# A change to a kernel

A Trainium2 kernel in Tile. Each change is traced through the code before it is run; then its result is given, and at the end why.

## The inputs

From the reference program:

~~~python
D_MODEL = 2048
BATCH = 1
SEQ = 256
DEPTH = 2
N_MIXERS = 4
ROPE_THETA = 500000.0
ROT_FRACTION = 4
NORM_EPS = 1e-6
NEG_INF = -1e30
Q_BLOCK = 128
MOBA_HEADS = D_MODEL // 128
MOBA_HEAD_DIM = 128
MOBA_BLOCK = 256
MOBA_TOPK = 3
MOBA_Q_CHUNK = 32
MLA_HEADS = D_MODEL // 128
MLA_Q_RANK = D_MODEL // 4
MLA_KV_RANK = D_MODEL // 4
MLA_NOPE_DIM = 128
MLA_ROPE_DIM = 64
MLA_V_DIM = 128
SWA_HEADS = D_MODEL // 64
SWA_KV_HEADS = SWA_HEADS // 8
SWA_HEAD_DIM = 64
SWA_WINDOW = 128
DIFF_HEADS = D_MODEL // 256
DIFF_HEAD_DIM = 128
D_FF = ((8 * D_MODEL // 3 + 255) // 256) * 256
CONV_WIDTH = 3
kernel_name = 'hybrid_moba_mla_swa_diff_convffn'
F32 = jnp.float32
~~~

The reference program's inputs, by name, type and shape:

~~~text
x: float32 [1, 256, 2048]
attn_norm: float32 [2, 2048]
ffn_norm: float32 [2, 2048]
moba_wq: float32 [1, 2048, 2048]
moba_wk: float32 [1, 2048, 2048]
moba_wv: float32 [1, 2048, 2048]
moba_gq: float32 [1, 128]
moba_gk: float32 [1, 128]
moba_wo: float32 [1, 2048, 2048]
mla_wq_a: float32 [1, 2048, 512]
mla_g_qa: float32 [1, 512]
mla_wq_b: float32 [1, 512, 3072]
mla_wkv_a: float32 [1, 2048, 576]
mla_g_kva: float32 [1, 512]
mla_wkv_b: float32 [1, 512, 4096]
mla_g_qn: float32 [1, 128]
mla_g_kn: float32 [1, 128]
mla_g_qr: float32 [1, 64]
mla_g_kr: float32 [1, 64]
mla_wo: float32 [1, 2048, 2048]
swa_wq: float32 [0, 2048, 2048]
swa_wk: float32 [0, 2048, 256]
swa_wv: float32 [0, 2048, 256]
swa_gq: float32 [0, 64]
swa_gk: float32 [0, 64]
swa_sinks: float32 [0, 32]
swa_wo: float32 [0, 2048, 2048]
diff_wq: float32 [0, 2048, 2048]
diff_wk: float32 [0, 2048, 2048]
diff_wv: float32 [0, 2048, 2048]
diff_gq: float32 [0, 128]
diff_gk: float32 [0, 128]
diff_lq1: float32 [0, 128]
diff_lk1: float32 [0, 128]
diff_lq2: float32 [0, 128]
diff_lk2: float32 [0, 128]
diff_g_sub: float32 [0, 256]
diff_wo: float32 [0, 2048, 2048]
ffn_w_gate: float32 [2, 2048, 5632]
ffn_w_up: float32 [2, 2048, 5632]
ffn_conv_w: float32 [2, 3, 5632]
ffn_conv_b: float32 [2, 5632]
ffn_w_down: float32 [2, 5632, 2048]
~~~

## The kernel

This version passes the check below. Parts that the changes do not touch are left out, as marked.

~~~python
import math
from contextlib import ExitStack
import numpy as np
import concourse.bass as bass
import concourse.tile as tile
from concourse import mybir
from concourse._compat import with_exitstack
F32 = mybir.dt.float32
F32R = mybir.dt.float32r
BF16 = mybir.dt.bfloat16
AF = mybir.ActivationFunctionType
ALU = mybir.AluOpType
PSUM = bass.MemoryType.PSUM
P = 128
S = 256
D = 2048
NT = S // P
KD = D // P
H = 16
DFF = 5632
NF = DFF // P
EPS = 1e-6
NEG = -1e30
MOBA_SCALE = 128 ** -0.5
MLA_SCALE = 192 ** -0.5
KVN = 288
C_AN, C_FN, C_GQA, C_GKVA, C_GQN, C_GKN, C_CW = 0, 32, 64, 68, 72, 73, 74
C_CB = C_CW + 6 * NF
C_END = C_CB + 2 * NF
T_MC, T_MS, T_LC, T_LS = 0, 64, 128, 256
T_END = 384
G_Q, G_K, G_QR, G_KR = 0, 128, 256, 320
G_END = 384
AHEAD_UNITS = 3
PAIRS = 3
AHEAD_PIECES = 4
WO_OPEN = 8
def halves(o):
    return o.rearrange("p (t s) -> p t s", t=2)
def woven(o):
    return o.rearrange("p t s -> p s t")
def unwoven(o):
    return o.rearrange("p (s t) -> p t s", t=2)
MLA_WEIGHTS = {"k": "mla_wkn", "q": "mla_wqn", "v": "mla_wv", "r": "mla_wqr"}
MLA_ORDER = [
# ... lines 46 to 48 left out
class Stream:
    def __init__(self, nc, raw_pool, part_pool, units, by_two):
        self.by_two = by_two
        self.nc, self.raw_pool, self.part_pool = nc, raw_pool, part_pool
        self.units = units
        self.pieces = [(u, i, n) for u, (_, k, n) in enumerate(units) for i in range(k)]
        self.raw, self.parts = {}, {}
        self.loaded = self.split_to = 0
    def load(self, upto):
        while self.loaded < min(upto, len(self.units)):
            u = self.loaded
            src, k, n = self.units[u]
            t = self.raw_pool.tile([P, 4 * 512], F32, name="raw")
            self.nc.sync.dma_start(t[:, : k * n], src)
            self.raw[u] = t
            self.loaded += 1
    def begin(self, load_x):
        ends = (2, 2, 3, 4, 6, 6, 8, 8, 10, 10, 13, 16)
        load_x(0, 1)
        at = 1
        for u in range(AHEAD_UNITS):
            src, k, n = self.units[u]
            self.raw[u] = t = self.raw_pool.tile([P, 4 * 512], F32, name="raw")
            for i in range(k):
                queue = self.nc.scalar if u == i == 0 else self.nc.sync
                queue.dma_start(t[:, i * n : (i + 1) * n], src[:, i * n : (i + 1) * n])
                end = ends[u * k + i]
                if end > at:
                    load_x(at, end)
                    at = end
        self.loaded = AHEAD_UNITS
    def split(self, upto):
        while self.split_to < min(upto, len(self.pieces)):
# ... lines 82 to 85 left out
            if i % 2 == 0:
                self.pair = [
                    self.part_pool.tile([P, 2 * 512], F32R, name=name) for name in ("whi", "wlo")
# ... lines 89 to 102 left out
            self.split_to += k
    def take(self, i):
        return self.parts.pop(i)
@with_exitstack
def trunk(ctx: ExitStack, tc: tile.TileContext, a, out):
    nc = tc.nc
    const = ctx.enter_context(tc.tile_pool(name="const", bufs=1))
    keep = ctx.enter_context(tc.tile_pool(name="keep", bufs=1))
    raw_pool = ctx.enter_context(tc.tile_pool(name="raw", bufs=AHEAD_UNITS))
    part_pool = ctx.enter_context(tc.tile_pool(name="parts", bufs=PAIRS))
    small = ctx.enter_context(tc.tile_pool(name="small", bufs=4))
    ps_acc = ctx.enter_context(tc.tile_pool(name="ps_acc", bufs=4, space=PSUM))
    ps_tp = ctx.enter_context(tc.tile_pool(name="ps_tp", bufs=2, space=PSUM))
    ps_sc = ctx.enter_context(tc.tile_pool(name="ps_sc", bufs=2, space=PSUM))
    ctx.enter_context(tc.manual_schedule())
    mm = nc.tensor.matmul
    def units_of(name, n=512):
        w = a[name]
        return [(w[u], w.shape[2] // n, n) for u in range(w.shape[0])]
    def grouped(name, per, g):
        return units_of(name)[g * per : (g + 1) * per]
# ... lines 124 to 132 left out
    for kind, g in MLA_ORDER:
# ... lines 134 to 138 left out
    def by_two(i):
        return 24 <= i < 4 * 48 or 4 * 196 <= i < 4 * 222
    ws = Stream(nc, raw_pool, part_pool, units, by_two)
    att = ExitStack()
    att_pool = att.enter_context(tc.tile_pool(name="att", bufs=2))
    xT = keep.tile([P, KD, S], F32, name="xT")
    par = const.tile([P, C_END], F32, name="par")
    ones = const.tile([P, 1], F32, name="ones")
    nc.gpsimd.memset(ones, 1.0)
    zeros = const.tile([P, 512], BF16, name="zeros")
    nc.vector.memset(zeros, 0.0)
    idle = ps_sc.tile([P, 512], F32, name="sc")
    for _ in range(10):
        mm(idle, zeros[:, :P], zeros, start=True, stop=True)
    warm = const.tile([P, 1], F32, name="warm")
    nc.scalar.activation(warm, ones, AF.Square)
    nc.sync.dma_start(par[:, :C_CW], a["par"][:, :C_CW])
    ws.begin(lambda j0, j1: nc.sync.dma_start(xT[:, j0:j1, :], a["xT"][:, j0:j1, :]))
    tab = const.tile([P, T_END], F32, name="tab")
    gains = const.tile([P, G_END], F32, name="gains")
    head_gain = const.tile([P, 2], F32, name="head_gain")
    turned_tab = const.tile([P, 2, 2 * NT, 32], F32, name="turned_tab")
    def load_constants():
        nc.sync.dma_start(par[:, C_CW:], a["par"][:, C_CW:])
        nc.sync.dma_start(tab, a["tab"])
        for off, name in (
            (G_Q, "moba_gq"), (G_K, "moba_gk"), (G_QR, "mla_g_qr"), (G_KR, "mla_g_kr"),
        ):
            src = a[name]
            n = src.shape[1]
            nc.sync.dma_start(
                gains[:, off : off + n],
                bass.AP(tensor=src.tensor, offset=src.offset, ap=[[0, P], [1, n]]),
            )
        for i, name in enumerate(("moba_gq", "moba_gk")):
            src = a[name]
            nc.sync.dma_start(
                head_gain[:, i : i + 1],
                bass.AP(tensor=src.tensor, offset=src.offset, ap=[[1, P], [1, 1]]),
            )
    def gained(dst, c, sn, rot, off):
        g = gains[:, off : off + rot]
        hf = rot // 2
        def over(s):
            return s[:, None, :].to_broadcast([P, NT, s.shape[1]])
        tc_ = tab[:, c : c + NT * rot].rearrange("p (t r) -> p t r", t=NT)
        ts_ = tab[:, sn : sn + NT * rot].rearrange("p (t r) -> p t r", t=NT)
        nc.vector.tensor_tensor(dst[:, :NT], tc_, over(g), op=ALU.mult)
        nc.vector.tensor_tensor(dst[:, NT:, :hf], ts_[:, :, :hf], over(g[:, hf:]), op=ALU.mult)
        nc.vector.tensor_tensor(dst[:, NT:, hf:], ts_[:, :, hf:], over(g[:, :hf]), op=ALU.mult)
    def moba_gains():
        nc.gpsimd.memset(head_gain[:32, :], 1.0)
        for i, off in enumerate((G_Q, G_K)):
            gained(turned_tab[:, i], T_MC, T_MS, 32, off)
    ident = const.tile([P, P], F32, name="ident")
    nc.gpsimd.memset(ident, 0.0)
# ... lines 195 to 198 left out
    mhalf = const.tile([P, 16], F32, name="mhalf")
    nc.gpsimd.memset(mhalf, -0.5)
    mask = const.tile([P, 3 * P], F32, name="mask")
# ... lines 202 to 209 left out
    def at(q, f, *args):
        side.setdefault(q, []).append((f, args))
    def first(q, f, *args):
        ahead.setdefault(q, []).append((f, args))
    def add(f, *args):
        quanta.append((f, args))
        return len(quanta) - 1
    def tok_major(state, lhs, kt, k_last, t_hi, t_lo, n):
        if kt == 0:
            state["acc"] = [ps_acc.tile([P, 512], F32, name="acc") for _ in range(NT)]
        src = lhs()
        def product(t, part):
            w = halves(t_lo if part == 1 else t_hi)[:, :, : n // 2]
            mm(
                state["acc"][t][:, :n], src[:, kt, t, int(part == 2)], woven(w),
                start=kt == 0 and part == 0, stop=kt == k_last and part == 2,
            )
# ... lines 227 to 232 left out
    def open_bank(state):
        state["acc"] = ps_acc.tile([P, 512], F32, name="acc")
    def feat_major(state, rhs, k0, k_last, first, t_hi, t_lo, n, half=0):
        if first and half == 0 and "acc" not in state:
            open_bank(state)
        src = rhs()
        o = state["acc"][:, half * S : (half + 1) * S]
        for k in range(n // P):
            kt = k0 + k
            w_hi, w_lo = t_hi[:, k * P : (k + 1) * P], t_lo[:, k * P : (k + 1) * P]
            hi, lo = (woven(src[:, kt, :, part]) for part in range(2))
            mm(o, w_hi, hi, start=first and k == 0, stop=False, skip_group_check=True)
            mm(o, w_hi, lo, start=False, stop=False, skip_group_check=True)
            mm(o, w_lo, hi, start=False, stop=kt == k_last, skip_group_check=True)
# ... lines 247 to 249 left out
        src = rhs()
# ... lines 251 to 262 left out
    class Norm:
        def __init__(self, gain_col, spread):
            self.gain_col, self.spread = gain_col, spread
            self.h, self.sq, self.kept = None, {}, None
        def high(self, j):
            if self.h is None:
                t = keep.tile([P, KD * 2 * S], F32R, name="h")
                self.h = t.rearrange("p (k t a s) -> p k t a s", k=KD, t=NT, a=2)
            g = par[:, self.gain_col + j : self.gain_col + j + 1]
            nc.scalar.activation(self.h[:, j, :, 0], halves(xT[:, j, :]), AF.Copy, scale=g)
        def low(self, j):
            g = par[:, self.gain_col + j : self.gain_col + j + 1]
            hi, lo = self.h[:, j, :, 0], self.h[:, j, :, 1]
            nc.vector.scalar_tensor_tensor(
                lo, halves(xT[:, j, :]), g, hi.bitcast(F32), op0=ALU.mult, op1=ALU.subtract
            )
        def scaled(self, j):
            self.high(j)
            self.low(j)
        def square(self, j):
            if j == 0:
                self.acc = small.tile([P, S], F32, name="nacc", bufs=1)
                nc.scalar.activation(self.acc, xT[:, j, :], AF.Square)
            else:
                self.sq[j] = small.tile([P, S], F32, name="nsq", bufs=3)
                nc.scalar.activation(self.sq[j], xT[:, j, :], AF.Square)
        def total(self, j):
            if j:
                nc.vector.tensor_tensor(self.acc, self.acc, self.sq.pop(j), op=ALU.add)
        def squares4(self, i):
            t = att_pool.tile([P, 4, S], F32, name=f"sq4{min(i, 1)}", bufs=1)
            nc.scalar.activation(t, xT[:, 4 * i : 4 * i + 4, :], AF.Square)
            if i == 0:
                self.acc4 = t
            self.sq4 = t
        def total4(self, i):
            if i < 4:
                nc.vector.tensor_tensor(self.acc4, self.acc4, self.sq4, op=ALU.add)
                return
            self.acc = small.tile([P, S], F32, name="nacc", bufs=1)
            nc.vector.tensor_reduce(
                out=self.acc, in_=self.acc4.rearrange("p k s -> p s k"), op=ALU.add,
                axis=mybir.AxisListType.X,
            )
        def plan(self, q, j):
            at(q, self.high, j)
            at(q, self.square, j)
            at(q + 1, self.low, j)
            at(q + 1, self.total, j)
        def now(self, j):
            self.high(j)
            self.square(j)
            self.low(j)
            self.total(j)
        def sums(self):
            self.rstd = column_rstd(self.acc, 1.0 / D, self.kept)
        def rows(self):
            self.rstd_b = spread_rows(self.rstd) if self.spread else None
    def column_rstd(acc, inv_n, kept=None):
        st = ps_tp.tile([P, 512], F32, name="tp")
        for t in range(NT):
            mm(st[:, t : t + 1], acc[:, t * P : (t + 1) * P], ones, start=True, stop=True)
        ms = small.tile([P, NT], F32, name="ms")
        nc.vector.tensor_scalar(ms, st[:, :NT], inv_n, EPS, op0=ALU.mult, op1=ALU.add)
        r = small.tile([P, NT], F32, name="rstd")
        nc.gpsimd.tensor_tensor(r, ms, mhalf[:, :NT], op=ALU.pow)
        if kept is not None:
            for f, o in kept:
                nc.vector.tensor_scalar(o, ms, EPS / (f * f), None, op0=ALU.mult)
        return r
    def spread_rows(r):
        pb = ps_tp.tile([P, 512], F32, name="tp")
        for t in range(NT):
            nc.tensor.transpose(
                pb[:, t * P : (t + 1) * P], r[:, t : t + 1].to_broadcast([P, P]), ident
            )
        rb = small.tile([P, S], F32, name="rstd_b", bufs=1)
        nc.scalar.copy(rb, pb[:, :S])
        return rb
    def residual(state, j, half):
        x = halves(xT[:, j, :])
        for i in range(2) if half is None else (half,):
            acc = unwoven(state["acc"][:, i * S : (i + 1) * S])
            nc.vector.tensor_tensor(x, x, acc, op=ALU.add)
    def store(j):
        nc.sync.dma_start(out[:, j, :], xT[:, j, :])
    class Heads:
        def __init__(self, state, n_heads, dh, tabs, scale, gain, factor=1.0, eps=None):
            self.eps = eps
            self.state, self.n, self.dh = state, n_heads, dh
            self.tabs, self.scale, self.gain, self.factor = tabs, scale, gain, factor
        def evac(self):
            n, dh = self.n, self.dh
            if dh == P:
                self.x = att_pool.tile([P, NT, n, dh], F32, name="qk", bufs=2)
            else:
                x = env["room"][:, 28:32].rearrange("p k s -> p (k s)")
                self.x = x.rearrange("p (t n d) -> p t n d", t=NT, n=n)
            for t in range(NT):
                dst = halves(self.x[:, t].rearrange("p n d -> p (n d)"))
                src = unwoven(self.state["acc"][t][:, : n * dh])
                if self.scale is None:
                    nc.scalar.copy(dst, src)
                else:
                    nc.scalar.activation(dst, src, AF.Copy, scale=self.scale()[:, t : t + 1])
        def squares(self):
            self.sq = att_pool.tile([P, NT * self.n, self.dh], F32, name="sq", tag="ro1", bufs=1)
            nc.scalar.activation(self.sq, self.x.rearrange("p t n d -> p (t n) d"), AF.Square)
        def squared(self):
            n = NT * self.n
            self.ms = small.tile([P, 16], F32, name="hms")[:, :n]
            nc.vector.tensor_reduce(
                out=self.ms, in_=self.sq, op=ALU.add, axis=mybir.AxisListType.X
            )
        def sums(self):
# ... lines 378 to 391 left out
            self.r = small.tile([P, 16], F32, name="hr" if self.dh == P else "rr")[:, :n]
            nc.gpsimd.tensor_tensor(self.r, self.ms, mhalf[:, :n], op=ALU.pow)
        def inverse(self):
            n = NT * self.n
            self.inv = small.tile([P, 16], F32, name="hinv", bufs=2)[:, :n]
            nc.vector.reciprocal(self.inv, self.r)
        def over(self, other, i0):
            r = self.r.rearrange("p (t n) -> p t n", t=NT)
            o = other.inv.rearrange("p (t n) -> p t n", t=NT)[:, :, i0 : i0 + self.n]
            nc.vector.tensor_tensor(r, r, o, op=ALU.mult)
        def scaled(self):
            n = NT * self.n
            x = self.x.rearrange("p t n d -> p (t n) d")
            nc.vector.tensor_tensor(
                x, x, self.r[:, :, None].to_broadcast([P, n, self.dh]), op=ALU.mult
            )
        def rotate(self, stage):
# ... lines 409 to 413 left out
            def over(s):
                return s[:, :, None, :].to_broadcast([P, NT, n, s.shape[2]])
            ct, st = tab_[:, :NT], tab_[:, NT:]
            if stage == 0:
                self.rot_parts = [
                    att_pool.tile([P, NT, n, rot], F32, name=name, bufs=1) for name in ("ro1", "ro2")
# ... lines 420 to 431 left out
        def turned(self, pair, i0):
            tp = ps_tp.tile([P, 512], F32, name="tp")
            flat = self.x.rearrange("p t n d -> p t (n d)")
            for i in range(2):
                for t in range(NT):
                    c = (i0 + i) * P
                    nc.tensor.transpose(
                        tp[:, (i * NT + t) * P : (i * NT + t + 1) * P], flat[:, t, c : c + P], ident
                    )
            pair["tp"] = tp
        def turned_out(self, dst, tp, i0):
            o = dst[:, i0 : i0 + 2, :].rearrange("p a s -> p (a s)")
            nc.scalar.activation(o, tp, AF.Copy, scale=self.gain())
    def three(o, w_hi, w_lo, m_hi, m_lo, start, stop):
        mm(o, w_hi, m_hi, start=start, stop=False)
        mm(o, w_hi, m_lo, start=False, stop=False)
        mm(o, w_lo, m_hi, start=False, stop=stop)
    class Head:
        def __init__(self, h, qT, kT, v, i, oT, scale, rope=None, parts=False):
            self.h, self.qT, self.kT, self.v, self.i = h, qT, kT, v, i
            self.oT, self.scale, self.rope, self.parts = oT, scale, rope, parts
        def factor(self):
            heads, i = self.scale
            return heads().r.rearrange("p (t n) -> p t n", t=NT)[:, :, i]
        def scores(self):
            sc = ps_sc.tile([P, 512], F32, name="sc")
            qT, kT, i = self.qT(), self.kT(), self.i
            if self.parts:
                (q0, q1), (k0, k) = qT, kT
                mm(sc[:, :P], q0[:, i], k0[:, i], start=True, stop=True)
                three(sc[:, P : 3 * P], q1[:, 0, i], q1[:, 1, i], k[:, 0, i], k[:, 1, i], True, True)
            else:
                qr0, qr1, kr0, kr = self.rope()
# ... lines 465 to 469 left out
        def biased(self):
            self.s = att_pool.tile([P, 3 * P], F32, name="s", bufs=3)
            self.st = small.tile([P, 8], F32, name="sst")
            for c, n, k in ((0, P, 0), (P, S, 1)):
                nc.vector.tensor_tensor_reduce(
                    out=self.s[:, c : c + n], in0=self.sc[:, c : c + n], in1=mask[:, c : c + n],
                    scale=1.0, scalar=-3e38, op0=ALU.add, op1=ALU.max,
                    accum_out=self.st[:, k : k + 1],
                )
            nc.vector.scalar_tensor_tensor(
                self.st[:, 2:4], self.st[:, 0:2], -1.0, self.factor(), op0=ALU.mult, op1=ALU.mult
            )
        def exps(self):
            for c, n, k in ((0, P, 0), (P, S, 1)):
                nc.scalar.activation(
                    self.s[:, c : c + n], self.s[:, c : c + n], AF.Exp,
                    bias=self.st[:, 2 + k : 3 + k], scale=self.factor()[:, k : k + 1],
                    accum_out=self.st[:, 4 + k : 5 + k],
                )
        def normal(self):
            nc.vector.reciprocal(self.st[:, 6:8], self.st[:, 4:6])
            for c, n, k in ((0, P, 0), (P, S, 1)):
                nc.vector.tensor_scalar(
                    self.s[:, c : c + n], self.s[:, c : c + n], self.st[:, 6 + k : 7 + k], None,
                    op0=ALU.mult,
                )
        def turn(self):
            tp = ps_tp.tile([P, 512], F32, name="tp")
            for c in range(3):
                nc.tensor.transpose(tp[:, c * P : (c + 1) * P], self.s[:, c * P : (c + 1) * P], ident)
            self.tp = tp
        def turned(self):
            if not self.parts:
                self.pT = att_pool.tile([P, 3 * P], F32, name="pT", bufs=2)
                nc.scalar.copy(self.pT, self.tp[:, : 3 * P])
                return
            self.pT = att_pool.tile([P, 2, S], F32R, name="pT", bufs=2)
            self.pT1 = att_pool.tile([P, P], F32, name="pT1", bufs=2)
            hi, lo = self.pT[:, 0], self.pT[:, 1]
            nc.scalar.copy(hi, self.tp[:, :S])
            nc.scalar.copy(self.pT1, self.tp[:, S : 3 * P])
            nc.vector.tensor_tensor(lo, self.tp[:, :S], hi.bitcast(F32), op=ALU.subtract)
        def values(self):
            o = ps_sc.tile([P, 512], F32, name="sc")
            v = self.v()
            vs = slice(self.i * P, (self.i + 1) * P)
            if self.parts:
                v0, v1 = v
                three(o[:, :S], v0[:, 0, vs], v0[:, 1, vs], self.pT[:, 0], self.pT[:, 1], True, False)
                mm(o[:, P:S], v1[:, vs], self.pT1, start=False, stop=True)
            else:
                mm(o[:, :S], v[:, 0, vs], self.pT[:, :S], start=True, stop=False)
                mm(o[:, P:S], v[:, 1, vs], self.pT[:, S:], start=False, stop=True)
            self.o = o
        def parted(self):
            oT = self.oT()
            hi, lo = oT[:, self.h, :, 0], oT[:, self.h, :, 1]
            o = halves(self.o[:, :S])
            nc.scalar.copy(hi, o)
            nc.vector.tensor_tensor(lo, o, hi.bitcast(F32), op=ALU.subtract)
        def plan(self, q, q_values):
            at(q, self.scores)
            at(q + 1, self.biased)
            at(q + 2, self.exps)
            at(q + 3, self.normal)
            at(q + 6, self.turn)
            at(q + 7, self.turned)
            at(q_values, self.values)
            at(q_values + 1, self.parted)
    n1 = Norm(C_AN, False)
    env = {}
    def moba_tiles(g):
        if g == 0:
            env["oT"] = att_pool.tile([P, H, NT, 2, P], F32R, name="oT", bufs=1)
        env["qT", g] = (
            att_pool.tile([P, 4, P], F32, name="q0", bufs=1),
            att_pool.tile([P, 2, 4, P], F32R, name="q1", bufs=1),
        )
        env["kT", g] = (
            att_pool.tile([P, 4, P], F32, name="k0", bufs=1),
            att_pool.tile([P, 2, 4, S], F32R, name="k", bufs=1),
        )
        env["v", g] = (
            att_pool.tile([P, 2, 512], F32R, name="v"), att_pool.tile([P, 512], F32, name="v1"),
        )
    def whole(o, src, gain):
        if gain is None:
            nc.scalar.copy(o, src)
        else:
            nc.scalar.activation(o, src, AF.Copy, scale=gain)
    def low_part(hi, lo, src, gain):
        if gain is None:
            nc.vector.tensor_tensor(lo, src, hi.bitcast(F32), op=ALU.subtract)
        else:
            nc.vector.scalar_tensor_tensor(
                lo, src, gain, hi.bitcast(F32), op0=ALU.mult, op1=ALU.subtract
            )
    def in_parts(hi, lo, src, gain):
        whole(hi, src, gain)
        low_part(hi, lo, src, gain)
    def queries_out(dst, tp, i0, gain):
        q0, q1 = dst
        src = tp.rearrange("p (a t s) -> p a t s", a=2, t=NT)
        hi, lo = q1[:, 0, i0 : i0 + 2], q1[:, 1, i0 : i0 + 2]
        whole(hi, src[:, :, 1], gain)
        whole(q0[:, i0 : i0 + 2], src[:, :, 0], gain)
        low_part(hi, lo, src[:, :, 1], gain)
    def keys_out(dst, tp, i0, gain):
        k0, k = dst
        src = tp.rearrange("p (a s) -> p a s", a=2)
        hi, lo = k[:, 0, i0 : i0 + 2], k[:, 1, i0 : i0 + 2]
        whole(hi, src, gain)
        whole(k0[:, i0 : i0 + 2], src[:, :, :P], gain)
        low_part(hi, lo, src, gain)
    def evac_parts(state, key, scale):
        v0, v1 = env[key]
        hi, lo = halves(v0[:, 0]), halves(v0[:, 1])
        first_, second = (unwoven(state["acc"][t][:, :512]) for t in range(NT))
        r = scale()
        nc.scalar.activation(hi, first_, AF.Copy, scale=r[:, 0:1])
        nc.vector.scalar_tensor_tensor(
            lo, first_, r[:, 0:1], hi.bitcast(F32), op0=ALU.mult, op1=ALU.subtract
        )
        nc.scalar.activation(halves(v1), second, AF.Copy, scale=r[:, 1:2])
    def evac_values(state, key, scale):
        for t in range(NT):
            dst, src = halves(env[key][:, t, :]), unwoven(state["acc"][t][:, :512])
            if scale is None:
                nc.scalar.copy(dst, src)
            else:
                nc.scalar.activation(dst, src, AF.Copy, scale=scale()[:, t : t + 1])
    def plan_turns(q, hs, out):
        for i0 in (0, 2):
            pair = {}
            at(q + i0 // 2, hs.turned, pair, i0)
            at(q + i0 // 2 + 1, lambda p=pair, i0=i0: out(p["tp"], i0))
    at(-1, n1.scaled, 0)
    eps_qk = const.tile([P, 2, NT], F32, name="eps_qk")
    n1.kept = [(MOBA_SCALE, eps_qk[:, 0]), (1.0, eps_qk[:, 1])]
    at(9, load_constants)
    at(17, moba_gains)
    for g in range(4):
        for kind in "qkv":
            state = {"first": g == 0 and kind == "q"}
            for kt in range(KD):
                q = add(tok_major, state, lambda: n1.h, kt, KD - 1)
                if g == 0 and kind == "q" and kt + 1 < KD:
                    first(q + 1, n1.scaled, kt + 1)
            if g == 0 and kind == "q":
                for i in range(4):
                    at(q + 5 + 3 * i, n1.squares4, i)
                for i in range(1, 5):
                    at(q + 7 + 3 * i, n1.total4, i)
                at(q + 21, n1.sums)
            if kind == "q":
                at(q, moba_tiles, g)
            if kind == "v":
                at(q, evac_parts, state, ("v", g), lambda: n1.rstd)
                q_v = q
                continue
            w = "qk".index(kind)
            hs = Heads(
                state, 4, P, lambda w=w: turned_tab[:, w], None,
                lambda w=w: head_gain[:, w : w + 1], 1.0 if w else MOBA_SCALE, eps_qk[:, w],
            )
            env[kind, g] = hs
            at(q, hs.evac)
            at(q + 1, hs.squares)
            if w:
                d = 0 if g else 6
                at(q + 2, hs.squared)
                at(q + d + 2, hs.sums)
                at(q + d + 5, hs.scaled)
                at(q + d + 5, hs.rotate, 0)
                at(q + d + 6, hs.rotate, 1)
                plan_turns(q + d + 9, hs, lambda tp, i0, g=g, hs=hs: keys_out(env["kT", g], tp, i0, hs.gain()))
                q_k = q + d + 11
            else:
                at(q + 2, hs.squared)
                at(q + (23 if g == 0 else 3), hs.sums)
                at(q + 4, hs.rotate, 0)
                at(q + 5, hs.rotate, 1)
                plan_turns(q + 8, hs, lambda tp, i0, g=g, hs=hs: queries_out(env["qT", g], tp, i0, hs.gain()))
        for i in range(4):
            hd = Head(
                4 * g + i, lambda g=g: env["qT", g], lambda g=g: env["kT", g], lambda g=g: env["v", g],
                i, lambda: env["oT"], (lambda g=g: env["q", g], i), parts=True,
            )
            q0 = q_k + 1 + (2 * i if g == 3 else 3 * i)
            hd.plan(q0, max(q0 + 9, q_v + 2 + i))
    def plan_wo(norm, order):
        states = {}
        seen = set()
        done = {}
        ready = []
        last = None
        for j, kq in order:
            wide = j >= WO_OPEN
            pr = j if wide else j // 2 - KD
            states.setdefault(pr, {})
            fresh = pr not in seen
            seen.add(pr)
            def work(t_hi, t_lo, n, j=j, kq=kq, pr=pr, fresh=fresh):
                if fresh:
                    open_bank(states[pr])
                feat_major(states[pr], lambda: env["oT"], 4 * kq, KD - 1, fresh, t_hi, t_lo, n, j % 2)
            def work_wide(t_hi, t_lo, n, kq=kq, pr=pr, fresh=fresh):
                feat_wide(states[pr], lambda: env["oT"], 4 * kq, KD - 1, fresh, t_hi, t_lo, n)
            last = add(work_wide if wide else work)
            done[j] = done.get(j, 0) + 1
            if wide:
                if done[j] == 4:
                    at(last, residual, states[pr], j, None)
                    ready.append((last, j))
            elif done[j] == 4 and done.get(j ^ 1, 0) == 4:
                for jj in (j & ~1, j | 1):
                    at(last, residual, states[pr], jj, jj % 2)
                    ready.append((last, jj))
        nxt = 0.0
        for i, (q, jj) in enumerate(ready):
            nxt = max(nxt, q + 1)
            if i < KD - 1:
                norm.plan(int(nxt), jj)
                nxt += 2.5
            else:
                at(int(nxt) - 1, norm.now, jj)
        at(last + 3, norm.sums)
        at(last + 4, norm.rows)
        return last
# ... lines 699 to 701 left out
    def open_ffn(layer):
        if layer == 0:
            att.close()
        else:
            att2.close()
        ffn["stack"] = ExitStack()
        ffn["pool"] = ffn["stack"].enter_context(tc.tile_pool(name=f"ffn{layer}", bufs=2))
        ffn["a"] = ffn["pool"].tile([P, NF, NT, 2, P], F32R, name="a", bufs=1)
        ffn["g"] = [ffn["pool"].tile([P, S + 2], F32, name=f"g{i}", bufs=1) for i in range(2)]
        for g in ffn["g"]:
            nc.vector.memset(g[:, 0:2], 0.0)
    class FTile:
        def __init__(self, layer, j, norm):
            self.layer, self.j, self.norm = layer, j, norm
            self.gate, self.up = {}, {}
        def cw(self, i):
            c = C_CW + (self.layer * 3 + i) * NF + self.j
            return par[:, c : c + 1]
        def rest(self, state):
            state["lo"] = ffn["pool"].tile([P, S], F32, name="lo")
            nc.scalar.copy(state["lo"], state["acc"][:, S:])
        def total(self, state):
            nc.vector.tensor_tensor(state["lo"], state["lo"], state["acc"][:, :S], op=ALU.add)
            return unwoven(state["lo"])
        def evac_gate(self):
            self.g = ffn["g"][self.j % 2]
            nc.vector.tensor_tensor(
                halves(self.g[:, 2:]), self.total(self.gate), halves(self.norm.rstd_b), op=ALU.mult
            )
        def conv_last(self):
            self.c = ffn["pool"].tile([P, S], F32, name="c")
            cb = C_CB + self.layer * NF + self.j
            nc.scalar.activation(
                self.c, self.g[:, 2:], AF.Identity, bias=par[:, cb : cb + 1], scale=self.cw(2)
            )
        def conv_rest(self):
            for i in (1, 0):
                nc.vector.scalar_tensor_tensor(
                    self.c, self.g[:, i : i + S], self.cw(i), self.c, op0=ALU.mult, op1=ALU.add
                )
        def silu(self):
            nc.scalar.activation(self.c, self.c, AF.Silu)
        def scaled(self):
            nc.vector.tensor_tensor(self.c, self.c, self.norm.rstd_b, op=ALU.mult)
        def product(self):
            c = halves(self.c)
            nc.vector.tensor_tensor(c, c, self.total(self.up), op=ALU.mult)
        def high(self):
            nc.scalar.copy(ffn["a"][:, self.j, :, 0], halves(self.c))
        def low(self):
            hi, lo = ffn["a"][:, self.j, :, 0], ffn["a"][:, self.j, :, 1]
            nc.vector.tensor_tensor(lo, halves(self.c), hi.bitcast(F32), op=ALU.subtract)
    def plan_gate_up(layer, norm):
        for j in range(NF):
            f = FTile(layer, j, norm)
            for kind, st in (("g", f.gate), ("u", f.up)):
                for kq in range(4):
                    q = add(lambda t_hi, t_lo, n, st=st, kq=kq: feat_wide(
                        st, lambda: norm.h, 4 * kq, KD - 1, kq == 0, t_hi, t_lo, n))
                if kind == "g":
                    if j == 0:
                        at(q, open_ffn, layer)
                    at(q, f.rest, st)
                    at(q + 1, f.evac_gate)
                    at(q + 2, f.conv_last)
                    at(q + 3, f.conv_rest)
                    at(q + 4, f.silu)
                    at(q + 4, f.scaled)
                else:
                    at(q, f.rest, st)
                    at(q + 1, f.product)
                    at(q + 2, f.high)
                    at(q + 3, f.low)
# ... lines 775 to 794 left out
    def open_mla():
        nonlocal att_pool
        ffn["stack"].close()
        att_pool = att2.enter_context(tc.tile_pool(name="att2", bufs=2))
        env["ckv"] = att_pool.tile([P, NT, 2 * KVN], F32, name="ckv", tag="ro2", bufs=1)
        env["ckvT"] = att_pool.tile([P, 4, NT, 2, P], F32R, name="ckvT", bufs=1)
        env["cqT"] = att_pool.tile([P, 4, NT, 2, P], F32R, name="cqT", bufs=1)
        env["oT"] = att_pool.tile([P, H, NT, 2, P], F32R, name="oT", bufs=1)
        env["qr0"] = att_pool.tile([P, 8, P], F32, name="qr0", bufs=1)
        env["qr1"] = att_pool.tile([P, 2, 8, P], F32R, name="qr1", bufs=1)
        env["kr0"] = att_pool.tile([P, 2, P], F32, name="kr0", bufs=1)
        env["kr"] = att_pool.tile([P, 2, 2, S], F32R, name="kr", bufs=1)
    def kva_evac(state, half):
        for t in range(NT):
            nc.scalar.activation(
                halves(env["ckv"][:, t, half * KVN : (half + 1) * KVN]),
                unwoven(state["acc"][t][:, :KVN]),
                AF.Copy, scale=n3.rstd[:, t : t + 1],
            )
    def kva_stats():
        ss = small.tile([P, NT, 2], F32, name="kvss")
        for t in range(NT):
            for k, (lo, hi) in enumerate(((0, 512), (512, 576))):
                junk = att_pool.tile([P, 512], F32, name="kvjunk", tag="ro1", bufs=1)
# ... lines 819 to 823 left out
        ms = small.tile([P, NT * 2], F32, name="kvms")
        nc.vector.tensor_scalar(ms, ss.rearrange("p t k -> p (t k)"), EPS, None, op0=ALU.add)
        env["kvr"] = small.tile([P, NT * 2], F32, name="kvr")
        nc.gpsimd.tensor_tensor(env["kvr"], ms, mhalf[:, : NT * 2], op=ALU.pow)
    def kva_scale():
        r = env["kvr"]
        for t in range(NT):
            c = env["ckv"][:, t]
            nc.vector.tensor_scalar(c[:, :512], c[:, :512], r[:, 2 * t : 2 * t + 1], None, op0=ALU.mult)
            nc.vector.scalar_tensor_tensor(
                c[:, 512:], c[:, 512:], r[:, 2 * t + 1 : 2 * t + 2], gains[:, G_KR : G_KR + 64],
                op0=ALU.mult, op1=ALU.mult,
            )
    def kva_rotate():
        env["krr"] = att_pool.tile([P, NT, 2, 64], F32, name="krr", bufs=1)
        for t in range(NT):
# ... lines 840 to 842 left out
            t1 = att_pool.tile([P, 64], F32, name="kro1", bufs=2)
            t2 = att_pool.tile([P, 64], F32, name="kro2", bufs=2)
# ... lines 845 to 849 left out
    def kva_turn(r):
        tp = ps_tp.tile([P, 512], F32, name="tp")
        for t in range(NT):
            nc.tensor.transpose(
                tp[:, t * P : (t + 1) * P], env["ckv"][:, t, r * P : (r + 1) * P], ident
            )
        env["ckv_tp", r] = tp
    def kva_turned(r):
        hi, lo = env["ckvT"][:, r, :, 0], env["ckvT"][:, r, :, 1]
        g = par[:, C_GKVA + r : C_GKVA + r + 1]
        in_parts(hi, lo, halves(env["ckv_tp", r][:, :S]), g)
    def kr_turn():
        tp = env["kr_tp"] = ps_tp.tile([P, 512], F32, name="tp")
        for t in range(NT):
            nc.tensor.transpose(
                tp[:, t * P : (t + 1) * P], env["krr"][:, t].rearrange("p i d -> p (i d)"), ident
            )
    def kr_turned():
        tp = env["kr_tp"]
        for i in range(2):
            rows = slice(i * 64, (i + 1) * 64)
            hi, lo = env["kr"][:, i, 0], env["kr"][:, i, 1]
            nc.vector.tensor_copy(hi[rows], tp[rows, :S])
            nc.vector.tensor_tensor(lo[rows], tp[rows, :S], hi[rows].bitcast(F32), op=ALU.subtract)
            nc.vector.tensor_copy(env["kr0"][rows, i], tp[rows, :P])
    cq = {}
    def cq_part(state, r):
        g = par[:, C_GQA + r : C_GQA + r + 1]
        src = unwoven(state["acc"][:, :S])
        hi, lo = env["cqT"][:, r, :, 0], env["cqT"][:, r, :, 1]
        nc.scalar.activation(hi, src, AF.Copy, scale=g)
        nc.vector.scalar_tensor_tensor(lo, src, g, hi.bitcast(F32), op0=ALU.mult, op1=ALU.subtract)
        if r == 0:
            cq["acc"] = att_pool.tile([P, S], F32, name="cacc", bufs=1)
            nc.scalar.activation(halves(cq["acc"]), src, AF.Square)
        else:
            sq = small.tile([P, S], F32, name="nsq", bufs=3)
            nc.scalar.activation(halves(sq), src, AF.Square)
            nc.vector.tensor_tensor(cq["acc"], cq["acc"], sq, op=ALU.add)
    def cq_sums():
        st = ps_tp.tile([P, 512], F32, name="tp")
        for t in range(NT):
            mm(st[:, t : t + 1], cq["acc"][:, t * P : (t + 1) * P], ones, start=True, stop=True)
        ms = small.tile([P, NT], F32, name="cms")
# ... lines 894 to 898 left out
        f = small.tile([P, NT], F32, name="cf")
        nc.gpsimd.tensor_tensor(f, ms, mhalf[:, :NT], op=ALU.pow)
        cq["scale"] = small.tile([P, NT], F32, name="cscale", bufs=1)
        nc.vector.tensor_tensor(cq["scale"], f, r, op=ALU.mult)
    def gained_tables():
        env["gtab"] = att_pool.tile([P, 2 * NT, 64], F32, name="gtab", bufs=1)
        gained(env["gtab"], T_LC, T_LS, 64, G_QR)
        for i in range(2):
            rest = slice((1 - i) * 64, (2 - i) * 64)
            nc.gpsimd.memset(env["kr0"][:, i], 0.0)
            for t in range(2):
                nc.vector.tensor_copy(env["kr"][rest, i, t], zeros[rest, :S])
# ... lines 911 to 927 left out
    for r in range(4):
        state = {}
        for kq in range(4):
            q = add(lambda t_hi, t_lo, n, st=state, kq=kq: feat_major(
                st, lambda: n3.h, 4 * kq, KD - 1, kq == 0, t_hi, t_lo, n))
        at(q, cq_part, state, r)
    at(q + 4, cq_sums)
    def open_room():
        t = keep.tile([P, KD * 2 * S], F32, name="room", tag="h")
        env["room"] = t[:, : 32 * S].rearrange("p (k s) -> p k s", k=32)
    at(q, open_room)
    def mla_tiles(g):
        i = 4 * (g % 2)
        env["qT", g] = env["room"][:, i : 4 + i]
        env["kT", g] = env["room"][:, 8 + i : 12 + i]
        i = 4 * (g % 3)
        env["v", g] = env["room"][:, 16 + i : 20 + i].rearrange("p (t c) s -> p t (c s)", t=NT)
    def column(c):
        return lambda: par[:, c : c + 1]
    for kind, g in MLA_ORDER:
        state = {}
        for kt in range(4):
            q = add(tok_major, state, lambda kind=kind: env["ckvT" if kind in "kv" else "cqT"], kt, 3)
        if kind == "k":
            at(q, mla_tiles, g)
        if kind == "v":
            at(q, evac_values, state, ("v", g), None)
            continue
        if kind == "r":
            hs = Heads(state, 8, 64, lambda: env["gtab"], lambda: cq["scale"], None, MLA_SCALE)
            env["r", g] = hs
            at(q, hs.evac)
            at(q + 1, hs.squares)
            at(q + 2, hs.squared)
            at(q + 3, hs.rotate, 0)
            at(q + 4, hs.rotate, 1)
            at(q + 2, hs.sums)
            at(q + 6, hs.inverse)
            plan_turns(q + 9, hs, lambda tp, i0, u=g: queries_out(
                (env["qr0"], env["qr1"]), tp, 4 * u + i0, None))
            continue
        hs = Heads(state, 4, P, None, None if kind == "k" else lambda: cq["scale"],
                   column(C_GKN if kind == "k" else C_GQN), 1.0 if kind == "k" else MLA_SCALE)
        at(q, hs.evac)
        at(q + 1, hs.squares)
        at(q + 2, hs.squared)
        at(q + 2, hs.sums)
        if kind == "q":
            at(q + 5, lambda hs=hs, g=g: hs.over(env["r", g // 2], g % 2 * 4))
        at(q + 5, hs.scaled)
        plan_turns(q + 8, hs, lambda tp, i0, g=g, hs=hs, kind=kind: hs.turned_out(env[kind + "T", g], tp, i0))
        if kind == "q":
            for i in range(4):
                h = 4 * g + i
                hd = Head(
                    h, lambda g=g: env["qT", g], lambda g=g: env["kT", g], lambda g=g: env["v", g],
                    i, lambda: env["oT"], (lambda g=g: env["r", g // 2], h % 8),
                    rope=lambda h=h: (
                        env["qr0"][:, h // 2], env["qr1"][:, :, h // 2],
                        env["kr0"][:, h % 2], env["kr"][:, h % 2],
                    ),
                )
                q0 = q + 11 + (2 if g == 3 else 3) * i
                hd.plan(q0, q0 + 9)
    n4 = Norm(C_FN + KD, True)
    plan_wo(n4, WO_ORDER2)
    plan_gate_up(1, n4)
    plan_down_feat(None)
    assert len(quanta) == len(ws.pieces), (len(quanta), len(ws.pieces))
    ws.split(1)
    for f, args in side.pop(-1):
        f(*args)
    for q, (f, args) in enumerate(quanta):
        for g, gargs in ahead.pop(q, []):
            g(*gargs)
        ws.split(q + min(1 + q // 6, AHEAD_PIECES) + (1 + q) % 2 * by_two(q))
        f(*args, *ws.take(q))
        for g, gargs in side.pop(q, []):
            g(*gargs)
# ... lines 1007 to 1010 left out
def wo_order(opened):
    order = []
    for lo, hi in ((0, opened), *((j, j + 2) for j in range(opened, KD, 2))):
        if hi - lo > 2:
            for kqs in ((0, 1), (2,), (3,)):
                order += [(j, kq) for j in range(lo, hi) for kq in kqs]
        else:
            order += [(j, kq) for j in range(lo, hi) for kq in range(4)]
    return order
WO_ORDER = WO_ORDER2 = wo_order(WO_OPEN)
def _units(pieces, per=4):
    n = pieces.shape[0]
    return np.ascontiguousarray(
        pieces.reshape(n // per, per, P, -1).transpose(0, 2, 1, 3).reshape(n // per, P, -1)
    )
def _by_token(w, n=512):
    k, m = w.shape
    return _units(w.reshape(k // P, P, m // n, n).transpose(2, 0, 1, 3).reshape(-1, P, n))
def _feature_pieces(w):
    k, m = w.shape
    return w.reshape(k // 512, 4, P, m // P, P).transpose(3, 0, 2, 1, 4).reshape(m // P, k // 512, P, 512)
def _by_feature(w, order=None):
    p = _feature_pieces(w)
    if order is not None:
        p = np.stack([p[j, kq] for j, kq in order])
    return _units(p.reshape(-1, P, 512))
def _columns(v):
    return v.reshape(-1, P).T
def _rotary(rot):
    half = rot // 2
    inv = np.float32(500000.0) ** (-np.arange(half, dtype=np.float32) / np.float32(half))
    ang = np.arange(S, dtype=np.float32)[:, None] * inv.astype(np.float32)[None, :]
    c, s = np.cos(ang).astype(np.float32), np.sin(ang).astype(np.float32)
    cc = np.concatenate([c, c], 1).reshape(NT, P, rot).transpose(1, 0, 2).reshape(P, NT * rot)
    ss = np.concatenate([-s, s], 1).reshape(NT, P, rot).transpose(1, 0, 2).reshape(P, NT * rot)
    return cc, ss
# ... lines 1047 to 1077 left out
def kernel(**inputs):
# ... lines 1079 to 1082 left out
    for name, v in _layout(inputs).items():
        v = np.ascontiguousarray(v)
        arrays[f"in_{name}"] = v
        aps[name] = nc.dram_tensor(
            f"in_{name}", v.shape, mybir.dt.from_np(v.dtype), kind="ExternalInput"
        ).ap()
    out = nc.dram_tensor("out_0", (P, KD, S), F32, kind="ExternalOutput").ap()
# ... lines 1090 to 1094 left out
~~~

## The check

Each version is built for the chip and then run in the instruction-level simulator with its race detector on. The run must end, and the outputs must be finite and agree with the reference within bounds. A version can fail by a data race, a semaphore race, a deadlock, NaN or inf, wrong values, a read of memory that it has not written, or a refusal by the build. The simulator fills memory that was never written with NaN and refuses most reads of bytes that still belong to an earlier tile. Tile gives a tile its slot at its first write; tiles of one tag take their slots in the order in which the code first writes them, while other ready work may be reordered; a deadlock over slots is found when the kernel is built. The race detector takes semaphore waits and drains, with what follows from them, as order. Queue order serves between TensorE's matmuls and transposes, except in the row-tile case below; on another engine it does not order a compute instruction's write after an earlier compute instruction's read, whatever the distance. It also counts as data races, when nothing orders them, two engines on one PSUM bank and 32-partition quadrant, reads included; two matmuls from different row tiles of one tiling mode into one bank and quadrant; and two Pool instructions in which different Q7 cores both read or both write the same 16 partitions, the cores being counted from each operand's start partition. A wait on an engine's compute instruction covers its earlier compute instructions. Most reads of SBUF or PSUM bytes last written under another tensor's name are refused, padding included.

## Change 1, to the kernel above

~~~diff
--- before.py
+++ after.py
@@ -34,6 +34,7 @@
 AHEAD_UNITS = 3
 PAIRS = 3
 AHEAD_PIECES = 4
+BY_PIECE = 5
 WO_OPEN = 8
 def halves(o):
     return o.rearrange("p (t s) -> p t s", t=2)
@@ -59,7 +60,9 @@
             u = self.loaded
             src, k, n = self.units[u]
             t = self.raw_pool.tile([P, 4 * 512], F32, name="raw")
-            self.nc.sync.dma_start(t[:, : k * n], src)
+            step = n if u < BY_PIECE else k * n
+            for c in range(0, k * n, step):
+                self.nc.sync.dma_start(t[:, c : c + step], src[:, c : c + step])
             self.raw[u] = t
             self.loaded += 1
     def begin(self, load_x):
@@ -157,25 +160,28 @@
     tab = const.tile([P, T_END], F32, name="tab")
     gains = const.tile([P, G_END], F32, name="gains")
     head_gain = const.tile([P, 2], F32, name="head_gain")
-    turned_tab = const.tile([P, 2, 2 * NT, 32], F32, name="turned_tab")
-    def load_constants():
-        nc.sync.dma_start(par[:, C_CW:], a["par"][:, C_CW:])
-        nc.sync.dma_start(tab, a["tab"])
-        for off, name in (
-            (G_Q, "moba_gq"), (G_K, "moba_gk"), (G_QR, "mla_g_qr"), (G_KR, "mla_g_kr"),
-        ):
-            src = a[name]
-            n = src.shape[1]
-            nc.sync.dma_start(
-                gains[:, off : off + n],
-                bass.AP(tensor=src.tensor, offset=src.offset, ap=[[0, P], [1, n]]),
-            )
-        for i, name in enumerate(("moba_gq", "moba_gk")):
+    turned_tab = att_pool.tile([P, 2, 2 * NT, 32], F32, name="turned_tab", bufs=1)
+    def load_gain(name, off):
+        src = a[name]
+        n = src.shape[1]
+        nc.sync.dma_start(
+            gains[:, off : off + n],
+            bass.AP(tensor=src.tensor, offset=src.offset, ap=[[0, P], [1, n]]),
+        )
+    def load_moba():
+        nc.sync.dma_start(tab[:, :T_LC], a["tab"][:, :T_LC])
+        for i, (name, off) in enumerate((("moba_gq", G_Q), ("moba_gk", G_K))):
+            load_gain(name, off)
             src = a[name]
             nc.sync.dma_start(
                 head_gain[:, i : i + 1],
                 bass.AP(tensor=src.tensor, offset=src.offset, ap=[[1, P], [1, 1]]),
             )
+    def load_rest():
+        nc.sync.dma_start(par[:, C_CW:], a["par"][:, C_CW:])
+        nc.sync.dma_start(tab[:, T_LC:], a["tab"][:, T_LC:])
+        load_gain("mla_g_qr", G_QR)
+        load_gain("mla_g_kr", G_KR)
     def gained(dst, c, sn, rot, off):
         g = gains[:, off : off + rot]
         hf = rot // 2
@@ -354,7 +360,7 @@
         def evac(self):
             n, dh = self.n, self.dh
             if dh == P:
-                self.x = att_pool.tile([P, NT, n, dh], F32, name="qk", bufs=2)
+                self.x = att_pool.tile([P, NT, n, dh], F32, name="qk", bufs=3)
             else:
                 x = env["room"][:, 28:32].rearrange("p k s -> p (k s)")
                 self.x = x.rearrange("p (t n d) -> p t n d", t=NT, n=n)
@@ -442,6 +448,16 @@
         def turned_out(self, dst, tp, i0):
             o = dst[:, i0 : i0 + 2, :].rearrange("p a s -> p (a s)")
             nc.scalar.activation(o, tp, AF.Copy, scale=self.gain())
+    class Slots:
+        def __init__(self):
+            self.used = []
+        def take(self, q):
+            while True:
+                u = sorted(self.used + [q])
+                if len(set(u)) == len(u) and all(c - a >= 3 for a, c in zip(u, u[2:])):
+                    self.used = u
+                    return q
+                q += 1
     def three(o, w_hi, w_lo, m_hi, m_lo, start, stop):
         mm(o, w_hi, m_hi, start=start, stop=False)
         mm(o, w_hi, m_lo, start=False, stop=False)
@@ -527,6 +543,19 @@
             o = halves(self.o[:, :S])
             nc.scalar.copy(hi, o)
             nc.vector.tensor_tensor(lo, o, hi.bitcast(F32), op=ALU.subtract)
+        def plan_by(self, q, tp, sc):
+            q = sc.take(q)
+            at(q, self.scores)
+            at(q + 1, self.biased)
+            at(q + 2, self.exps)
+            at(q + 3, self.normal)
+            q_turn = tp.take(q + 6)
+            at(q_turn, self.turn)
+            at(q_turn + 1, self.turned)
+            q_values = sc.take(q_turn + 3)
+            at(q_values, self.values)
+            at(q_values + 1, self.parted)
+            return q
         def plan(self, q, q_values):
             at(q, self.scores)
             at(q + 1, self.biased)
@@ -598,16 +627,21 @@
                 nc.scalar.copy(dst, src)
             else:
                 nc.scalar.activation(dst, src, AF.Copy, scale=scale()[:, t : t + 1])
-    def plan_turns(q, hs, out):
+    def plan_turns(q, hs, out, slots=None):
         for i0 in (0, 2):
             pair = {}
-            at(q + i0 // 2, hs.turned, pair, i0)
-            at(q + i0 // 2 + 1, lambda p=pair, i0=i0: out(p["tp"], i0))
+            if slots is not None:
+                q = slots.take(q)
+            at(q, hs.turned, pair, i0)
+            at(q + 1, lambda p=pair, i0=i0: out(p["tp"], i0))
+            q += 1
+        return q
     at(-1, n1.scaled, 0)
     eps_qk = const.tile([P, 2, NT], F32, name="eps_qk")
     n1.kept = [(MOBA_SCALE, eps_qk[:, 0]), (1.0, eps_qk[:, 1])]
-    at(9, load_constants)
-    at(17, moba_gains)
+    at(12, load_moba)
+    at(44, load_rest)
+    at(20, moba_gains)
     for g in range(4):
         for kind in "qkv":
             state = {"first": g == 0 and kind == "q"}
@@ -620,7 +654,7 @@
                     at(q + 5 + 3 * i, n1.squares4, i)
                 for i in range(1, 5):
                     at(q + 7 + 3 * i, n1.total4, i)
-                at(q + 21, n1.sums)
+                at(q + 25, n1.sums)
             if kind == "q":
                 at(q, moba_tiles, g)
             if kind == "v":
@@ -636,7 +670,7 @@
             at(q, hs.evac)
             at(q + 1, hs.squares)
             if w:
-                d = 0 if g else 6
+                d = 0 if g else 9
                 at(q + 2, hs.squared)
                 at(q + d + 2, hs.sums)
                 at(q + d + 5, hs.scaled)
@@ -646,10 +680,11 @@
                 q_k = q + d + 11
             else:
                 at(q + 2, hs.squared)
-                at(q + (23 if g == 0 else 3), hs.sums)
-                at(q + 4, hs.rotate, 0)
-                at(q + 5, hs.rotate, 1)
-                plan_turns(q + 8, hs, lambda tp, i0, g=g, hs=hs: queries_out(env["qT", g], tp, i0, hs.gain()))
+                at(q + (27 if g == 0 else 3), hs.sums)
+                d = 0 if g else 2
+                at(q + d + 4, hs.rotate, 0)
+                at(q + d + 5, hs.rotate, 1)
+                plan_turns(q + d + 8, hs, lambda tp, i0, g=g, hs=hs: queries_out(env["qT", g], tp, i0, hs.gain()))
         for i in range(4):
             hd = Head(
                 4 * g + i, lambda g=g: env["qT", g], lambda g=g: env["kT", g], lambda g=g: env["v", g],
@@ -944,6 +979,7 @@
         env["v", g] = env["room"][:, 16 + i : 20 + i].rearrange("p (t c) s -> p t (c s)", t=NT)
     def column(c):
         return lambda: par[:, c : c + 1]
+    slots_tp, slots_sc = Slots(), Slots()
     for kind, g in MLA_ORDER:
         state = {}
         for kt in range(4):
@@ -964,7 +1000,7 @@
             at(q + 2, hs.sums)
             at(q + 6, hs.inverse)
             plan_turns(q + 9, hs, lambda tp, i0, u=g: queries_out(
-                (env["qr0"], env["qr1"]), tp, 4 * u + i0, None))
+                (env["qr0"], env["qr1"]), tp, 4 * u + i0, None), slots_tp)
             continue
         hs = Heads(state, 4, P, None, None if kind == "k" else lambda: cq["scale"],
                    column(C_GKN if kind == "k" else C_GQN), 1.0 if kind == "k" else MLA_SCALE)
@@ -975,7 +1011,10 @@
         if kind == "q":
             at(q + 5, lambda hs=hs, g=g: hs.over(env["r", g // 2], g % 2 * 4))
         at(q + 5, hs.scaled)
-        plan_turns(q + 8, hs, lambda tp, i0, g=g, hs=hs, kind=kind: hs.turned_out(env[kind + "T", g], tp, i0))
+        q_out = plan_turns(
+            q + 8, hs, lambda tp, i0, g=g, hs=hs, kind=kind: hs.turned_out(env[kind + "T", g], tp, i0),
+            slots_tp,
+        )
         if kind == "q":
             for i in range(4):
                 h = 4 * g + i
@@ -987,8 +1026,7 @@
                         env["kr0"][:, h % 2], env["kr"][:, h % 2],
                     ),
                 )
-                q0 = q + 11 + (2 if g == 3 else 3) * i
-                hd.plan(q0, q0 + 9)
+                q_out = hd.plan_by(q_out + 1, slots_tp, slots_sc) + 1
     n4 = Norm(C_FN + KD, True)
     plan_wo(n4, WO_ORDER2)
     plan_gate_up(1, n4)
~~~

### Trace

1. The hunks, in order.
 - `BY_PIECE = 5`; `Stream.load` cuts units below 5 into pieces (tag `raw`).
 - `turned_tab` (1 KiB) moves from `const` to `att_pool`; constants load in two parts.
 - `qk` goes from 2 to 3 buffers (4 KiB each).
 - `Slots`, `plan_by` and `plan_turns(slots)` place uses of `ps_tp` and `ps_sc`, two banks each.
 - MoBA: load 12 and 44, gains 20, sums +25/+27, `d` 9 and 2.
 - MLA: turns and heads take slots from `slots_tp` and `slots_sc`.

2. Pieces. `begin` sets `self.loaded = AHEAD_UNITS` = 3, so only units 3 and 4 are cut. With k=4, n=512, c = 0, 512, 1024, 1536 covers all 2048 columns of the tile. Nothing is left unwritten.

3. Constants. `load_moba` at 12 writes `tab[:, :128]`, the MoBA gains and `head_gain`. `moba_gains` at 20 reads `tab` and the gains, sets `head_gain[:32]` to 1.0 and writes `turned_tab`. The first query rotation is at 15+2+4 = 21. `tab[:, T_LC:]`, the MLA gains and `par[:, C_CW:]` arrive at 44, long before MLA or the convolution. Each is written before it is read.

4. MoBA sums. The last `total4` is at 15+7+12 = 34, `n1.sums` at 40. Query sums come at 42, key sums at 31+9+2 = 42, and key scaling at 45. `n1.sums` writes `eps_qk` first. Query turns at 25 and 26 do not need `r`. This closes.

5. Space, MLA phase, in bytes per partition with 32-byte padding. `const`: 1728+32+1024+32+1536+1536+32+512+64+1536+32 = 8064. `keep` 16384+32768 = 49152; `raw` 24576; `parts` 24576; printed `small` tags 7072. `att2`: ro2 4608, ckvT 8192, cqT 8192, oT 32768, qr0 4096, qr1 8192, kr0 1024, kr 4096, ro1 4096, qk 12288, s 4608, pT 3072, krr 1024, kro1 and kro2 1024, cacc 1024, gtab 1024 = 99328. Total 212768, against about 208 KiB (the Trainium skill, SBUF, gives about 208 KiB usable). It fits only narrowly on the printed tags; any unseen tiles in left-out lines are not counted. The MoBA phase gives 113440 + 97792 = 211232.

6. How dense may slots be? `c - a >= 3` allows two uses in any three quanta. But a run at spacing 2, such as 22, 24, 26, admits nothing between: 22, 23, 24 spans 2. Within a group, each head starts at least 2 after the previous one and puts its values at turn+3, that is start+9 or later. Does one group's value run block the next group's scores?

7. `MLA_ORDER` itself is left out. It has 14 units of four quanta (k, q, v for four groups, r for two), so MLA covers 56 quanta; number them 0 to 55. Trial order: r0 k0 q0 v0 k1 q1 v1 r1 k2 q2 v2 k3 q3 v3.
 - q0 ends at 11 and turns at 19, 20. Scores 22, 24, 26, 28; turns 28, 30, 32, 34; values 31, 33, 35, 37.
 - k1 turns at 27 and 35, q1 at 37 and 38. Scores 40, 42, 44, 46; values 49, 51, 53, 55.
 - r1 40, 41; k2 43, 44; q2 is pushed to 53, 55. Scores 57, 59, 61, 63; values 66, 68, 70, 72.
 - k3 56, 58; q3 59, 61. The first score is 64 (63 is taken), with values 73. The next wants 66: 66 taken, 67 to 72 refused or taken, 73 taken, 74 gives 72, 73, 74; it lands on 75. Then 77 and 79. Values 84, 86, 88.

8. Does that hang on the trial order? Take turns as never binding and q units as early as wanted, with heads starting at 22, after r0, k0 and q0. Scores: 22 to 28; 30, 40, 42, 44; 46, 48, 58, 60; 62, 64, 66, 76. The last values are at 85. The queue of `ps_sc` uses, not the order of units, sets this end.

9. Who needs the end? `plan_wo` starts at 56. `wo_order(8)` gives 16 quanta of kq 0 and 1 (56 to 71), 8 of kq 2 (72 to 79), 8 of kq 3 (80 to 87). The kq 3 pieces read `oT` heads 12 to 15 from quantum 80. Head 15's `parted` is at 89 in the trial order, 86 in the ideal. Head 11's is at 73, while 72 already reads it. Under the old formula, head 15 had 51+11+6+9+1 = 78 and head 11 had 39+11+9+9+1 = 69, both in time.

10. So the product is written into the program before the writes of those parts of `oT`. Tile takes the dependency from code order, so the read would meet bytes of `att2` that this tile has not written. That is a refused read if the program ever runs.

11. Does anything stop it earlier? `room` is a tile of `keep` with `tag="h"`, and `keep` has `bufs=1`. `n4.h` is another tile of that tag. Pair 0 and 1 completes at 56+25 = 81, so `norm.plan(82, 0)` puts `n4.high(0)` in quantum 82 on ScalarE. That first write needs `room` released, thus after all its accessors.

12. `env["v", 3]` lies in `room`, and head 15's `values` at 88 reads it on TensorE. That matmul needs `self.pT`, made by `nc.scalar.copy(self.pT, ...)` at 86. Under `manual_schedule()` this copy stands behind `n4.high(0)` in ScalarE's order; the Trainium skill, on PSUM, states that ScalarE's queue is strict FIFO. `high` waits for `room`, `room` for `values`, `values` for the copy, the copy for `high`. In the ideal of step 8 the same ring appears: copy at 83, values at 85.

13. Other slots, briefly. `s` with 3 buffers: biased at start+1, turn at start+6, four heads at spacing 2; the fourth is biased at start+7, after the first turn. `pT` with 2: values of head n come before turned of head n+2. The three `qk` buffers cover the delayed key turns (k1 from 19 to 35, the third next evacuation at 39). These close.

14. Weighing. The cycle over the single `h` slot is found when the kernel is built, before any simulated read, so it ranks above the early reads of `oT`, which would come next. The remaining doubt is the unseen `MLA_ORDER`. The forecast is a deadlock.

Verdict before the run: it deadlocks (chance of passing: 8 in 100).

### Result

The version deadlocked.

~~~text
DeadlockException: Deadlock detected!
Tile raw_12994 (needed by I-12995, InstDMACopy from kernel.py::65) is waiting for a slot of tag 'raw' (without tag= or offset=, a tile's tag is its name) of pool 'raw' (bufs=3); all of that tag's slots are held by raw_12725, raw_12804, raw_12897.
Tile h_12945 (needed by I-12946, InstActivation from kernel.py::278) is waiting for a slot of tag 'h' (without tag= or offset=, a tile's tag is its name) of pool 'keep' (bufs=1); all of that tag's slots are held by room_11324.
If the tiles on a line above must be live at the same time, raise bufs= for their tag or give some of them another tag.
  line 1128, in kernel: with tile.TileContext(nc) as tc:
~~~

## Trying a fix

Steps 11 and 12 found it: h_12945, needed by I-12946, waits for `room_11324` in `keep` (bufs=1), because `Slots` puts the last `values` beyond quantum 82. raw_12994 is the stalled weight stream behind it. A repair must end the heads before quantum 80 reads them.

~~~diff
--- before.py
+++ after.py
@@ -455,5 +455,5 @@
             while True:
                 u = sorted(self.used + [q])
-                if len(set(u)) == len(u) and all(c - a >= 3 for a, c in zip(u, u[2:])):
+                if all(c - a >= 2 for a, c in zip(u, u[2:])):
                     self.used = u
                     return q
@@ -1017,4 +1017,5 @@
         )
         if kind == "q":
+            q_out -= g == 3
             for i in range(4):
                 h = 4 * g + i
~~~

A bank taken at a is released at a+1, so a third use at a+2 still follows a release in code order. In the trial order the last group scores at 62, 64, 66, 68; values end at 77 and `parted` at 78, before 80; head 11 ends at 67, before 72. Turns are not delayed there, so `s` and `pT` close. Doubts are the unseen `MLA_ORDER`, with one quantum spare, and the narrow space margin. Chance of passing: 73 in 100.

The patched version passed the check.

The pass confirms that the build orders this version and that the reads of `oT` meet written bytes; it was not run on a chip. The cure keeps `Slots` but gives up its spacing of 3 and its demand that no two uses share a quantum. Neither hunk ran alone. "before quantum 80" covers heads 12 to 15; heads 8 to 11 are read from 72. "Turns are not delayed" holds for head turns; the guessed order moves `q3`'s second from 60 to 61. That `raw_12994` stalls behind `h` rests on the partly left-out `split`.

## Why change 1 failed

The rule comes from the kernel's code: `room` has `tag="h"` in `keep` with `bufs=1`, so the next `h` can be written only after the last use of `room`, and nothing that this use needs may stand behind that write. Before the change, `hd.plan(q0, q0 + 9)` fixed each head's end. In the trial order the last `values` was at 51+11+6+9 = 77, before `high` at 82.

On a chip. The build stops while the instructions are being ordered, so no program exists and nothing reaches a chip.

The trace in hindsight. The forecast was right. Step 12 decided it, and steps 7 to 9 supply its numbers, which recount the same. Step 7 rests on a guessed order. Step 8 is one greedy placement and no bound over all orders, so its last sentence says more than it shows. Step 12 also takes `manual_schedule()` to keep code order on ScalarE; its body is not printed, but the result agrees. The second fault, `oT` read at 72 and 80 before its parts are written, was not run by itself. In the same trial order the patched version ends `parted` at 67 for head 11 and 78 for head 15, so it closes both faults, the second with one quantum to spare. The pass also settles the doubt of step 5: the tiles fit in the space.

To carry over. When a change lets a scheduler push work later under a fixed code order, find the last use of each tile whose slot a later tile of its tag takes over, and check that neither that use nor anything that it waits for stands behind the later tile's first write.
